# A change to a kernel

A Trainium2 kernel in raw Bass. Each change is traced through the code before it is run; then its result is given, and at the end why.

## The inputs

From the reference program:

~~~python
D_MODEL = 1024
BATCH = 1
SEQ = 512
DEPTH = 1
CHUNK = 64
MAX_STREAM_CHUNKS = 64
POOL_WINDOWS = (2, 4, 8, 16)
POOL_GROUPS = len(POOL_WINDOWS)
D_POOL = D_MODEL // 2
POOL_GW = D_POOL // POOL_GROUPS
D_CONV = D_MODEL // 2
CONV_WIDTH = 31
N_HEADS = 8
QK_NOPE = 64
QK_ROPE = 32
V_HEAD = 64
Q_LORA = 384
KV_LORA = 256
ROPE_THETA = 10000.0
Q_BLOCK = 128
N_BRANCH = 3
OFF_CONV = D_POOL
OFF_Q = OFF_CONV + 2 * D_CONV
OFF_KV = OFF_Q + Q_LORA
OFF_KR = OFF_KV + KV_LORA
OFF_GATE = OFF_KR + QK_ROPE
D_IN = OFF_GATE + N_BRANCH * D_MODEL
IN_SPLITS = (OFF_CONV, OFF_Q, OFF_KV, OFF_KR, OFF_GATE)
N_EXPERTS = 16
N_GROUPS = 4
EXPERTS_PER_GROUP = N_EXPERTS // N_GROUPS
TOPK_GROUPS = 1
TOP_K = 2
D_EXPERT = 512
MOE_BLOCK = 128
D_PLE = 256
DEEPNORM_ALPHA = (2 * DEPTH) ** 0.25
DEEPNORM_BETA = (8 * DEPTH) ** -0.25
LN_EPS = 1e-5
RMS_EPS = 1e-6
DEPTH_2 = 2
N_EVEN = (DEPTH_2 + 1) // 2
N_ODD = DEPTH_2 // 2
ALPHA = (2 * DEPTH_2) ** 0.25
BETA = (8 * DEPTH_2) ** -0.25
def setup_inputs(seed=0):
    out = dict(first_inputs(seed))
    for name, value in second_inputs(seed + 1).items():
        if name != "x":
            out[name + "_2"] = value
    return out
def setup_inputs(seed=0):
    import zlib
    import numpy as np
    out = dict(_drawn_inputs(seed))
    spreads = {}
    factors = {'conv_ln_b': 3.173,
     'q_norm_g': 5.097,
     'kv_norm_g': 4.255,
     'ssm_conv_b_2': 8.0,
     'ssm_d_2': 3.714,
     'ssm_norm_g_2': 8.0,
     'ffn_conv_b_2': 8.0}
    for name, (base, spread) in spreads.items():
        noise = np.random.default_rng([zlib.crc32(name.encode()), seed]).standard_normal(out[name].shape)
        drawn = base * np.exp(spread * noise) if base else spread * noise
        out[name] = jnp.asarray(drawn.astype(out[name].dtype))
    for name, factor in factors.items():
        out[name] = (out[name] * factor).astype(out[name].dtype)
    return out
~~~

## The kernel

This version passes the check below. Parts that the changes do not touch are left out, as marked.

~~~python
from contextlib import ExitStack
import numpy as np
import concourse.bass as bass
from concourse import mybir
F32 = mybir.dt.float32
I32 = mybir.dt.int32
ALU = mybir.AluOpType
ACT = mybir.ActivationFunctionType
AX = mybir.AxisListType
P = 128
S = 512
D = 1024
# ... lines 13 to 47 left out
    out, at = {}, 0
# ... lines 49 to 99 left out
def build(nc, w_stream, x, p, positions, par, cst, x_tok, y_slots, out):
    with ExitStack() as ctx:
# ... lines 102 to 134 left out
        att_q, att_v, att_masked, att_max, att_rs, att_prob = (
            sem(n) for n in ("att_q", "att_v", "att_masked", "att_max", "att_rs", "att_prob"))
# ... lines 137 to 157 left out
        bias_row, bias_masked = ([sem(f"{k}{n}") for n in range(4)] for k in ("bias_row", "bias_masked"))
# ... lines 159 to 169 left out
        def ar(at, n, w=S, rows=slice(0, P)):
# ... lines 171 to 324 left out
        ATT = {
            "att": dict(n=HEADS1, K=NOPE + ROPE, QH=ar(_m["QH"], 8), KH=ar(_m["KH"], 8), V=ar(_m["V"], 4, 512),
                        O=ZB[:, 4:8], PR=R, PTS=[arena[:, _m[k]:_m[k] + 1280] for k in ("PTS", "CQ")],
                        QB=ar(_m["QB"], 2), VB=ar(_m["VB"], 8, 64), scale=float((NOPE + ROPE) ** -0.5),
                        mask=cm("mask_mla"), h0=0),
            "fatt": dict(n=FOX_H, K=66, QH=ar(_x["QH"], 16), KH=ar(_x["KH"], 16), V=ar(_x["V"], 4, 1024),
                         O=ar(_x["O"], 8), PR=R, PTS=[arena[:, _x[k]:_x[k] + 1280] for k in ("PTS", "PTS2")],
                         QB=ar(_x["QB"], 2), VB=ar(_x["VB"], 8, 64), scale=-0.125, mask=None, h0=HEADS1),
# ... lines 333 to 335 left out
        BIAS_DIAGONAL = [arena[:, _x["F"] - 512 + n:_x["F"] + 2048 + n].rearrange("p (q c) -> p q c", c=640)[:, :, 512:640]
# ... lines 337 to 2021 left out
            def value_outputs(n, g, t):
                a, _, b, c = (value_bank(t, m) for m in range(4))
                act.wait_ge(st_prod, value_at("prod", (4, 6, 7)[n - 1], g, t))
                if n == 1:
                    act.activation(value_out(g, t, 0, 0), a, ACT.Copy).then_inc(st_out, 1)
                if n == 2:
                    act.activation(value_out(g, t, 1, 0), b, ACT.Copy).then_inc(st_out, 1)
                if n == 3:
                    act.activation(value_out(g, t, 0, 1), c, ACT.Copy).then_inc(st_out, 1)
            for n in range(1, 4):
                for t in range(2):
                    value_copies(n, 0, t)
            for n in range(1, 4):
                for t in range(2):
                    value_outputs(n, 0, t)
            for n in range(1, 4):
                value_copies(n, 1, 0)
            for n in range(1, 4):
                value_outputs(n, 1, 0)
            for n in range(1, 4):
                value_copies(n, 1, 1)
            def two_outputs():
                value_outputs(1, 1, 1)
                value_outputs(2, 1, 1)
            attention("fatt", two_outputs, lambda: value_outputs(3, 1, 1), lambda: first_copy("fout", 0))
            copies("fout", 0, begun=True)
            copies("fout", 1)
            residual_norm("lnm1")
            ffn(1, "lnf1")
        @block.vector
        def _(dve):
            step = Count(dve_step)
            def sync():
                dve.wait_ge(dve_step, step.now())
            def norm_dve(name, between=None, behind=None):
                n = NORMS[name]
                t = A0[name]
                if n["ln"]:
                    a_ready(dve, t)
                    for k in range(n["c"]):
                        ins = dve.scalar_tensor_tensor(out=n["src"][:, k], in0=abank(t)[:, :],
                                                       scalar=-1.0 / (n["c"] * P), in1=n["src"][:, k],
                                                       op0=ALU.mult, op1=ALU.add)
                        ins.then_inc(ln_centred, 1)
                    dve.wait_ge(ln_centred, n["centred"] + n["c"])
                    dve.engine_nop().then_inc(a_out[t % 4], 1)
                    t += 3
                if between:
                    between()
                a_read(dve, t)
                dve.reciprocal(RSTD[:, :], STD[:, :]).then_inc(ln_rstd, 1)
                dve.wait_ge(ln_rstd, n["n"] + 1)
                if behind:
                    behind()
                for k in range(n["c"]):
                    if not n["ln"]:
                        dve.wait_ge(ln_squared, n["squared"] + k + 1)
                    dve.tensor_tensor(n["src"][:, k], n["src"][:, k], RSTD[:, :], ALU.mult).then_inc(ln_scaled, 1)
            def add_squares(name):
                n = NORMS[name]
                v = n["sq"]
                for k in range(1, n["c"]):
                    dve.wait_ge(ln_squared, n["squared"] + k + 1)
                    sync()
                    ins = dve.tensor_tensor(v[:, 0], v[:, 0], v[:, k], ALU.add)
                    if k < n["c"] - 1:
                        step.inc(ins)
                return ins
            def attention(name, around=None, behind=None):
                a = ATT[name]
                def maxima(h, part, i=None):
                    for n in (2 * part, 2 * part + 1):
                        q, t = NT - 1 - n, T0[name] + 4 * h + n
                        m_ready(dve, t, i, 8)
                        dve.tensor_tensor(mbank(t)[:, q * P:(q + 1) * P], mbank(t)[:, q * P:(q + 1) * P],
                                          a["mask"], ALU.add).then_inc(att_masked, 1)
                    for n in (2 * part, 2 * part + 1):
                        q, t = NT - 1 - n, T0[name] + 4 * h + n
                        c = 8 * (h % 2) + q
                        dve.wait_ge(att_masked, lin(i, 8, 4 * (a["h0"] + h) + n + 1))
# ... lines 2102 to 2108 stand in the diff
                        m_ready(dve, t)
                        dve.tensor_tensor_reduce(mbank(t)[:, 0:w], mbank(t)[:, 0:w], BIAS[h % 4][:, q * S:q * S + w], 1.0,
                                                 MOST_FLOAT, ALU.add, ALU.min,
                                                 accum_out=stat[:, 16 + c:17 + c]).then_inc(att_max, 1)
                def probabilities(h, part, i=None):
                    c = 8 * (h % 2) + 6 - 2 * part
                    for n in (2 * part, 2 * part + 1):
                        m_read(dve, T0[name] + 4 * h + n, i, 8)
                    dve.reciprocal(stat[:, 28 + c:30 + c], stat[:, c:c + 2]).then_inc(att_rs, 1)
                    dve.wait_ge(att_rs, lin(i, 4, 2 * (a["h0"] + h) + part + 1))
                    for n in (2 * part, 2 * part + 1):
                        q = NT - 1 - n
                        pr = a["PR"][:, 4 * (h % 2) + q, 0:(q + 1) * P]
                        r = 32 + 8 * (h % 2) + q
                        dve.tensor_scalar(pr, pr, stat[:, r:r + 1], None, ALU.mult).then_inc(att_prob, 1)
                def transposed(h, i=None):
                    t = transposed_tile(name, h, 1)
                    a_ready(dve, t, i, 8)
                    dve.tensor_copy(a["PTS"][h % 2][:, 512:896], abank(t)[:, 0:384]).then_inc(a_out[t % 4], 1)
                def step_of_heads(h, i=None):
                    probabilities(h - 1, 0, i)
                    probabilities(h - 1, 1, i)
                    maxima(h, 0, i)
                    maxima(h, 1, i)
                n = a["n"]
                if name == "fatt":
                    biased_maxima(0, 0)
                    biased_maxima(0, 1)
                    behind()
                    for h in range(1, n):
                        probabilities(h - 1, 0)
                        probabilities(h - 1, 1)
                        biased_maxima(h, 0)
                        biased_maxima(h, 1)
                        if h % 2 == 0:
                            transposed(h - 1)
                else:
                    maxima(0, 0)
                    maxima(0, 1)
                    with dve.Fori(0, n // 2 - 1) as i:
                        step_of_heads(1, i)
                        step_of_heads(2, i)
                        transposed(1, i)
                    step_of_heads(n - 1)
                probabilities(n - 1, 0)
                probabilities(n - 1, 1)
                if around:
                    around(lambda: transposed(n - 1))
                else:
                    transposed(n - 1)
            def sums_of_weights(stage, p, i=None, between=None):
                first, each = STAGE_SLABS[stage]
                slab = first + each * p
                def blocks(q, n=1):
                    at = ((slab + q // 2) % NS) * SLAB * P + (q % 2) * S
                    return ring[:, at:at + n * S]
                for n in (slab, slab + 1):
                    dve.wait_ge(slab_full[n % NS], lin(i, 16, 16 * (n // NS + 1)))
                s = SUMS[stage][p % 2]
                step.inc(dve.tensor_tensor(s[:, 0:2], blocks(2, 2).rearrange("p (q n) -> p q n", q=2),
                                           blocks(0).rearrange("p (q n) -> p q n", q=1).to_broadcast([P, 2, S]),
                                           ALU.subtract))
                if between:
                    between()
                sync()
                step.inc(dve.tensor_tensor(s[:, 2], s[:, 1], blocks(2), ALU.add))
                sync()
                dve.tensor_tensor(s[:, 3], blocks(1), s[:, 2], ALU.subtract).then_inc(st_weights, 1)
            def sums_of_gates(k, i=None):
                def parts(o):
                    v = G[:, 2 * k + o] if i is None else one(G[:, bass.ds(i * 2 + (2 * k + o), 1), :])
                    return quarters(v, 0), quarters(v, 1)
                def t(q):
                    return by_quarter(TSD[:, 4 * k + q] if i is None else one(TSD[:, bass.ds(i * 4 + (4 * k + q), 1), :]))
                (x11, x12), (x21, x22) = parts(0), parts(1)
                step.inc(dve.tensor_tensor(t(0), x11, x12, ALU.subtract))
                step.inc(dve.scalar_tensor_tensor(out=t(2), in0=x12, scalar=-1.0, in1=x22, op0=ALU.mult, op1=ALU.subtract))
                sync()
                step.inc(dve.tensor_tensor(t(1), x22, t(0), ALU.subtract))
                sync()
# ... lines 2189 to 3438 left out
        def _(pool):
# ... lines 3440 to 3493 left out
                    pool.wait_ge(table_known, 1)
                    index = XIDX[:, b % 2:b % 2 + 1]
                    pool.tensor_copy(index, IDX[:, bass.ds(mapped(pool, b, i), 1)]).then_inc(x_index, 1)
                    pool.wait_ge(x_index, lin(i, 4, b - 1))
                    if i is not None:
                        pool.sem_inc(pool_waited, 1)
                pool.indirect_dma_start(XG[:, b % 2], None, x_tok,
                                        bass.IndirectOffsetOnAxis(ap=index, axis=0), bounds_check=S - 1, oob_is_err=False)\
                    .then_inc(xg_loaded[b % 2], 16)
            rows = y_slots.rearrange("b p d -> (b p) d")
            def send(b, i=None):
                em_read(pool, down_tile(b), i)
                em_read(pool, down_tile(b) + 1, i)
                index = YROW[:, 0:1]
                if b or i is not None:
                    index = YIDX[:, b % 2:b % 2 + 1]
                    pool.tensor_copy(index, YROW[:, bass.ds(mapped(pool, b, i), 1)]).then_inc(x_index, 1)
                    pool.wait_ge(x_index, lin(i, 4, b + 3))
                    if i is not None:
                        pool.sem_inc(pool_waited, 1)
                pool.indirect_dma_start(rows, bass.IndirectOffsetOnAxis(ap=index, axis=0), YO[:, b % 2], None,
                                        bounds_check=NB * P - 1, oob_is_err=False).then_inc(yo_sent[b % 2], 16)
            for b in range(3):
                gather(b)
            pool.wait_ge(y_filled, 16)
            send(0)
            rounds = rounds_to_run(pool) + 1
            with pool.Fori(0, rounds) as i:
                gather(3, i)
                gather(4, i)
                send(1, i)
                send(2, i)
            for n in range(2):
                pool.wait_ge(yo_sent[n], lin(rounds, 16, 16 * (1 - n)))
            pool.sem_inc(pool_waited, 1)
            for q in range(NT):
                for n in range(2):
                    g = 2 * q + n
                    pool.indirect_dma_start(YG[:, g], None, y_slots.rearrange("b p d -> (b p) d"),
                                            bass.IndirectOffsetOnAxis(ap=DI[:, 4 * n + q:4 * n + q + 1], axis=0))\
                        .then_inc(yg_loaded[g], 16)
            acs_rows = y_slots[0, 0:8].rearrange("p (o n) -> (p o) n", o=2)
            def row_to_all(h):
                pool.dma_start(ROW[:, h % 4], acs_rows[h:h + 1].to_broadcast([P, S])).then_inc(acs_row[h % 4], 16)
            pool.wait_ge(dte, 1)
            pool.dma_start(acs_rows, ACS[0:16, :]).then_inc(acs_stored, 16)
            pool.wait_ge(acs_stored, 16)
            for h in range(4):
                row_to_all(h)
            pool.wait_ge(xbc_done, 12)
            for h in range(SSM_H):
                pool.wait_ge(ssd_u, h + 1)
                if h >= 2:
                    a_ready(pool, pair_tile(h // 2 - 1))
                pool.tensor_tensor(CSB[:, h % 2], EB[:, h % 2], XBC[:, 10 + h // 8], ALU.mult).then_inc(ssd_e, 1)
                if 1 <= h < SSM_H - 3:
                    pool.wait_ge(ssd_l, h)
                    row_to_all(h + 3)
                pool.wait_ge(ssd_e, h + 1)
            pool.wait_ge(f_cum, 1)
            pool.dma_start(f_row, F8[0:16, 0]).then_inc(f_stored, 16)
            pool.wait_ge(st_out, st_at("out", "fqk", C8, 0))
            pool.wait_ge(st_sum, st_at("sum", "fqk", C8, 0))
            KH = ATT["fatt"]["KH"]
            for h in range(FOX_H):
                pool.tensor_copy(KH[64:128, h], KH[0:64, h]).then_inc(k_twice, 1)
                pool.wait_ge(k_twice, h + 1)
            def all_values():
                pool.wait_ge(st_out, value_at("out", 3, 1, 1))
                pool.wait_ge(st_sum, value_at("sum", 2, 1, 1))
            def queries_of(h):
                a = ATT["fatt"]
                if h >= 2:
                    pool.wait_ge(m_full, T0["fatt"] + 4 * (h - 2) + 4)
                q = a["QH"][0:64, h].rearrange("p (m r s) -> p m r s", m=2, r=2)
                for r in range(2):
                    ins = pool.tensor_copy(a["QB"][64 * r:64 * r + 64, h % 2, 0:2 * P].rearrange("p (m s) -> p m s", m=2),
                                           q[:, :, 1 - r])
                ins.then_inc(att_q, 1)
                pool.wait_ge(att_q, a["h0"] + h + 1)
# ... lines 3574 to 3580 stand in the diff
                    a_ready(pool, values_tile("fatt", h - 2, 1))
                pool.tensor_copy(a["VB"][:, 4 * (h % 2):4 * (h % 2) + 4, :], a["V"][:, :, h * 64:h * 64 + 64])\
                    .then_inc(att_v, 1)
                pool.wait_ge(att_v, a["h0"] + h + 1)
            queries_of(0)
            mask_bias(0)
            queries_of(1)
            mask_bias(1)
            queries_of(2)
            all_values()
            columns_of(0)
            columns_of(1)
            mask_bias(2)
            mask_bias(3)
            for h in range(3, FOX_H - 1, 2):
                queries_of(h)
                mask_bias(h + 1)
                queries_of(h + 1)
                mask_bias(h + 2)
                columns_of(h - 1)
                columns_of(h)
            queries_of(FOX_H - 1)
            columns_of(FOX_H - 2)
            columns_of(FOX_H - 1)
def _blocks(w, cols):
    k = w.shape[0] // P
    return [w[i * P:(i + 1) * P, c:c + P] for c in cols for i in range(k)]
def _tiles(w, a=0, b=None):
    return _blocks(w, range(a, w.shape[1] if b is None else b, P))
def _wide(w, width):
    k = w.shape[0] // P
    return [w[i * P:(i + 1) * P, c + j:c + j + P]
            for c in range(0, w.shape[1], width) for i in range(k) for j in range(0, width, P)]
def _pair(w, col1, col2, padded=True):
    u, g = _blocks(w, [col1]), _blocks(w, [col2])
    none = [np.zeros((P, P), np.float32)] * (4 - len(u) // 2) if padded else []
    return g[0::2] + none + u[1::2] + none + u[0::2] + none + g[1::2] + none
def _stream(a):
    w_in = a["w_in"][0]
    off = np.cumsum([0, 512, 512, 512, QL, KVL, ROPE])
    kr = w_in[:, off[5]:off[6]]
    krs = np.concatenate([kr[:, 16:], kr[:, :16]], 1)
    b = []
    for j in range(2):
        b += _blocks(w_in, [off[1] + j * P, off[2] + j * P])
    b += _blocks(w_in, [3 * P])
    for j in (2, 3):
        b += _pair(w_in, off[1] + j * P, off[2] + j * P)
    b += _pair(w_in, off[3], off[3] + P) + _pair(w_in, off[3] + 2 * P, off[4]) + _pair(w_in, off[4] + P, 0)
    b += _pair(np.concatenate([kr] * 4 + [krs] * 4, 1), 0, P) + _pair(w_in, P, 2 * P)
    uq = a["w_uq"][0].reshape(QL, HEADS1, NOPE + ROPE)
    b += _tiles(uq[:, :, :NOPE].reshape(QL, -1))
    for r in range(2):
        rope = uq[:, 4 * r:4 * r + 4, NOPE:]
        b += _tiles(rope.reshape(QL, -1)) + _tiles(np.concatenate([rope[..., 16:], rope[..., :16]], -1).reshape(QL, -1))
    ukv = a["w_ukv"][0].reshape(KVL, HEADS1, NOPE + VH)
    b += _tiles(ukv[:, :, :NOPE].reshape(KVL, -1)) + _wide(ukv[:, :, NOPE:].reshape(KVL, -1), 512)
    branches = []
    for g, name in ((0, "pool_proj"), (2, "mla_proj"), (1, "conv_proj")):
        at = off[6] + g * D
        for m in range(0, C8, 2):
            b += _pair(w_in, at + m * P, at + (m + 1) * P)
            branches += _pair(a[name][0], m * P, (m + 1) * P, False)
    b += _pair(a["w_out"][0], 0, P) + _pair(a["w_out"][0], 2 * P, 3 * P) + 2 * _tiles(a["w_out"][0], 4 * P)
    b += _tiles(a["ple_gate"][0], 0, 4 * P)
    for e in range(EXPERTS):
        b += _wide(a["exp_w_up"][0, e], FE) + _wide(a["exp_w_down"][0, e], 512)
    b += _tiles(a["ple_proj"][0], 0, 4 * P) + _tiles(a["ple_gate"][0], 6 * P) + _tiles(a["ple_proj"][0], 4 * P)
    s = a["sc_ssm_w_in_2"][0]
    for m in range(C8):
        b += _pair(s, D + m * P, 2 * D + m * P)
    for at in (0, 4 * D, 3 * D):
        for m in range({0: 4, 4 * D: 6, 3 * D: 4}[at]):
            b += _pair(s, at + 2 * m * P, at + (2 * m + 1) * P)
    w = _tiles(a["sc_ssm_w_out_2"][0])
    for m in (4, 5, 6, 7, 0, 1, 2, 3):
        b += w[16 * m:16 * m + 8]
    for g in (0, 1):
        for m in range(4):
            b += w[16 * m + 8 + 4 * g:16 * m + 12 + 4 * g]
# ... lines 3661 to 3778 left out
~~~

## The check

Each version is built for the chip and then run in the instruction-level simulator with its race detector on. The run must end, and the outputs must be finite and agree with the reference within bounds. A version can fail by a data race, a semaphore race, a deadlock, NaN or inf, wrong values, a read of memory that it has not written, or a refusal by the build. The simulator fills memory that was never written with NaN and refuses most reads of bytes that still belong to an earlier tile.

## Change 1, to the kernel above

~~~diff
--- before.py
+++ after.py
@@ -2102,7 +2102,7 @@
                         dve.tensor_reduce(stat[:, 16 + c:17 + c], mbank(t)[:, 0:(q + 1) * P], AX.X, ALU.max,
                                           negate=True).then_inc(att_max, 1)
                 def biased_maxima(h, part):
-                    dve.wait_ge(bias_masked[h % 4], 16 * (h // 4 + 1))
+                    dve.wait_ge(bias_masked[h % 4], h // 4 + 1)
                     for n in (2 * part, 2 * part + 1):
                         q, t = NT - 1 - n, T0[name] + 4 * h + n
                         c, w = 8 * (h % 2) + q, (q + 1) * P
@@ -3574,7 +3574,9 @@
             def mask_bias(h):
                 pool.wait_ge(bias_row[h % 4], 16 * (h // 4 + 1))
                 mask = cm("mask_fox").rearrange("p (q s) -> p q s", q=1).to_broadcast([P, NT, P])
-                pool.dma_start(BIAS_DIAGONAL[h % 4], mask, accum_op=ALU.add).then_inc(bias_masked[h % 4], 16)
+                pool.tensor_tensor(BIAS_DIAGONAL[h % 4], BIAS_DIAGONAL[h % 4], mask, ALU.add)\
+                    .then_inc(bias_masked[h % 4], 1)
+                pool.wait_ge(bias_masked[h % 4], h // 4 + 1)
             def columns_of(h):
                 a = ATT["fatt"]
                 if h >= 2:
~~~

### Trace

1. Hunks in order.
 - `biased_maxima` on the Vector queue: the wait on `bias_masked[h % 4]` falls from `16 * (h // 4 + 1)` to `h // 4 + 1`. No buffer or bank changes.
 - `mask_bias` on the Pool queue: the accumulating `pool.dma_start` becomes `pool.tensor_tensor` with output and first input `BIAS_DIAGONAL[h % 4]` and second input the broadcast `mask`. Its increment is 1 instead of 16.
 - Same function: a Pool wait on `bias_masked[h % 4]` is added.

2. Semaphore values. There are four semaphores, from `for n in range(4)`. Head 0 adds 1 to semaphore 0, so it holds 1; Vector waits for 0 // 4 + 1 = 1. Head 4 makes it 2, with a wait for 2. `FOX_H` is 16 by the shape `ar(_x["QH"], 16)` and `KH`; head 15 is the fourth user of semaphore 3, and 15 // 4 + 1 = 4. Increment and wait agree at the first, middle and last trip. Both parts of `biased_maxima` wait for the same value, which is harmless.

3. Does the Pool queue mask every head? The printed order gives 0, 1, 2, 3, then the loop `range(3, FOX_H - 1, 2)`: h = 3 masks 4 and 5, h = 5 masks 6 and 7, and h = 13 masks 14 and 15. Each head appears once and in order, so semaphore 0 receives heads 0, 4, 8, 12 in that order.

4. Can two increments meet one wait? Both come from Pool instructions, and Pool waits for the earlier value before it goes on, so the increment for head 4 follows the completed one for head 0. A value of 1 can only mean head 0. Any users of `bias_masked` in the omitted lines cannot be checked; the two printed consumers were both converted or added.

5. Legality of the operands. In its printed line, `BIAS_DIAGONAL` slices 2560 columns of `arena`, rearranges them as 4 by 640 and keeps 512:640. Block q starts at F + n + 640q, which is 512q + 128q inside the slot; q = 3 covers 1920 to 2048, the end of the slice. The shape is [P, 4, 128]. The mask is viewed as [P, 1, 128] and broadcast to [P, 4, 128], so the shapes match. Partitions come from dim 0, all later dims step along the row. Both operands are slices of on-chip memory by the way they are used elsewhere (`arena`, and `a["mask"]` from `cm`); no PSUM is involved, which Pool could not reach. Pool already runs `tensor_tensor` in `CSB`.

6. In-place hazard: does the add read bytes that it has already overwritten? Output and first input are the same pattern, so every element is read and written at its own address. The second input is a separate constant. Nothing shifts.

7. Who writes the bytes before the read? `pool.wait_ge(bias_row[h % 4], 16 * (h // 4 + 1))` stays above the add, so the row load has fully landed: 16 for head 0, 32 for head 4. The constant's load and the row loader stand in omitted lines. The old transfer was issued at this same point of the Pool queue, so the ordering ahead of the add is the one that the old read and write of the same bytes had.

8. After the add. Vector reads `BIAS[h % 4][:, q * S:q * S + w]`, whose last 128 columns are the diagonal block, only after the completion increment of the add. Reuse of the slot for head h + 4 must follow that Vector read; the add precedes it through `bias_masked`, so it is ordered transitively before the refill if the refill is ordered after the read.

9. Neighbours on Pool. `queries_of` ends with a wait on `att_q`; the new add ends with a wait on its own increment, and then come `columns_of` or `queries_of`. The Trainium skill's GPSIMD page warns that consecutive Pool instructions are no barrier between cores; the added wait closes that, and the add touches different memory from `QB` and `VB` anyway.

10. Could the extra Pool wait close a cycle? It waits for the add just issued, which needs only `bias_row`. The old DMA already held the queue for `bias_row` before issue. Nothing new depends on Vector or Scalar. Contention with Vector on the shared port delays an instruction but, per the skill's SBUF page, the loser merely blocks until the other finishes.

11. Values. Both forms add the mask once to the diagonal in fp32, since `MOST_FLOAT`-seeded reduction and arena data are float. No rounding path differs noticeably.

12. Weighing: no printed line yields a fault. The riskiest new access is the Pool write into the diagonal, closed before by the `bias_row` wait and after by Vector's `bias_masked` wait of `h // 4 + 1`. The forecast is a pass, with the hidden row loader as the remaining doubt.

Verdict before the run: it passes the check (chance of passing: 87 in 100).

### Result

The version passed the check. It also gave the right result on a Trainium2 chip.

## Why change 1 passed

A near version failed with a data race:

~~~text
RaceCondition: Serialization hazard (Pool instruction with Q7 core 4 writing SBUF partitions 64-79 then Pool instruction with Q7 core 0 writing SBUF partitions 64-79): the earlier instruction is Pool instruction #138 and engine Pool is only synchronized with Pool instructions through #137 when the current instruction issues; two Q7 cores both reading, or both writing, the same 16 SBUF partitions at the same time can corrupt data and hang the Pool engine (seen on trn2 hardware). Make the Pool engine wait for the earlier instruction's completion before it issues the current one.
Earlier instruction:
[cut]
~~~

From that version to this one:

~~~diff
--- before.py
+++ after.py
@@ -3577,4 +3577,5 @@
                 pool.tensor_tensor(BIAS_DIAGONAL[h % 4], BIAS_DIAGONAL[h % 4], mask, ALU.add)\
                     .then_inc(bias_masked[h % 4], 1)
+                pool.wait_ge(bias_masked[h % 4], h // 4 + 1)
             def columns_of(h):
                 a = ATT["fatt"]
~~~

The easiest place to break is `mask_bias(0)` followed at once by `queries_of(1)`, which for heads below 2 begins with no wait.

The add writes a [P, NT, P] block starting at partition 0, so Q7 core 4 writes partitions 64-79. In `queries_of`, the copy with r = 1 writes `a["QB"][64 * r:64 * r + 64, ...]`, which starts at partition 64. Cores are counted from the operand's start partition, so core 0 writes partitions 64-79.

The rule comes from the message: two Q7 cores must not both read, or both write, the same 16 partitions at once. It goes by partitions, so different buffers do not help.

The near version lacks only `pool.wait_ge(bias_masked[h % 4], h // 4 + 1)`. Its message names core 4 then core 0 on 64-79, with Pool synchronized only through #137. Likely #137 is the last copy of `queries_of(0)`, covered by its `att_q` wait, #138 is the add of `mask_bias(0)`, and the later instruction is the r = 1 copy of `queries_of(1)`. The added line holds Pool until the add completes.

The kernel before the change issued a DMA there, so that step wrote none of the diagonal block's data through the Q7 compute lanes.

The trace in hindsight. Step 9 decided it, but only partly: it credits the added wait under the skill's warning on consecutive Pool instructions, and never finds the conflict of cores 4 and 0 on partitions 64-79.

Step 9 is false in "the add touches different memory from `QB` and `VB` anyway" as a safeguard: the hazard goes by partitions, and the near version fails with exactly that separation. It is also false in "then come `columns_of` or `queries_of`": `mask_bias(2)` is followed directly by `mask_bias(3)`.

Step 12 names the right access, the Pool write into the diagonal, but is false in taking it as closed by the `bias_row` and Vector waits alone: without the added Pool wait that write is the earlier instruction of the near version's fault.

Steps 7 and 8 rest on left-out lines for the constant's load, the row loader and slot reuse. The pass settles these doubts for the simulator run, and the right output on the chip agrees.

To carry over. When a Pool DMA becomes a Pool compute instruction, compare its start partition with that of the neighbouring Pool instructions: if different Q7 cores would both read, or both write, the same 16 partitions, a completion wait or an explicit drain must stand between them, even when the buffers differ.
